# Rescheduling the leftover adaLN modulation steps between the mLSTM projections and its output projection

A Trainium2 kernel in Tile, reviewed for correctness before it was run.

## The reference

~~~python
import jax, jax.numpy as jnp
from jax import lax
import numpy as np
D_MODEL = 1024
BATCH = 1
SEQ = 512
DEPTH = 2
N_MIXERS = 2
N_MLSTM = (DEPTH + 1) // 2
N_HGRN = DEPTH // 2
CHUNK = 64
M_HEADS = 8
M_DV = D_MODEL // M_HEADS
M_DQK = M_DV // 2
M_QK = M_HEADS * M_DQK
M_V = M_HEADS * M_DV
M_PROJ = 2 * M_QK + 2 * M_V + 2 * M_HEADS
CONV_K = 4
IGATE_CAP = 15.0
HG_EXPAND = 128
HG_HEADS = D_MODEL // HG_EXPAND
HG_DK = HG_EXPAND
HG_DV = D_MODEL // HG_HEADS
HG_PROJ = 2 * HG_HEADS * HG_DK + 2 * D_MODEL
D_FF = 2816
N_EXPERTS = 8
TOP_K = 2
D_FF_EXPERT = D_FF // 2
EPS = 1e-6
NEG = -1e30
F_FLOOR = 1e-30
kernel_name = 'hybrid_mlstm_hgrn2_adaln_moe'
def rmsnorm(x, w):
    x32 = x.astype(jnp.float32)
    y = x32 * lax.rsqrt(jnp.mean(x32 * x32, axis=-1, keepdims=True) + EPS)
    return (y * w.astype(jnp.float32)).astype(x.dtype)
def head_rmsnorm(h, w):
    nh, dh = h.shape[1], h.shape[3]
    y = h * lax.rsqrt(jnp.mean(h * h, axis=-1, keepdims=True) + EPS)
    return y * w.astype(jnp.float32).reshape(1, nh, 1, dh)
def split_heads(a, nh):
    b, s, _ = a.shape
    return a.reshape(b, s, nh, -1).transpose(0, 2, 1, 3)
def merge_heads(a):
    b, h, s, d = a.shape
    return a.transpose(0, 2, 1, 3).reshape(b, s, h * d)
def to_chunks(a):
    b, h, s = a.shape[:3]
    return jnp.moveaxis(a.reshape((b, h, s // CHUNK, CHUNK) + a.shape[3:]), 2, 0)
def from_chunks(a):
    a = jnp.moveaxis(a, 0, 2)
    b, h, nc, l = a.shape[:4]
    return a.reshape((b, h, nc * l) + a.shape[4:])
def causal_conv(x, w, b):
    ch = x.shape[-1]
    y = lax.conv_general_dilated(x, w[:, None, :].astype(x.dtype), window_strides=(1,),
                                 padding=[(w.shape[0] - 1, 0)],
                                 dimension_numbers=('NWC', 'WIO', 'NWC'),
                                 feature_group_count=ch)
    return y + b.astype(x.dtype)
def mlstm_chunkwise(q, k, v, li, f_pre):
    bsz, nh, _, dk = q.shape
    dv = v.shape[-1]
    lf = jax.nn.log_sigmoid(f_pre)
    mask = jnp.tril(jnp.ones((CHUNK, CHUNK), dtype=bool))
    def step(carry, xs):
        c_st, n_st, m_st = carry
        qc, kc, vc, lic, lfc = xs
        b = jnp.cumsum(lfc, axis=-1)
        d = jnp.where(mask, b[..., :, None] - b[..., None, :] + lic[..., None, :], NEG)
        inter = b + m_st[..., None]
        m_t = jnp.maximum(inter, jnp.max(d, axis=-1))
        w_inter = jnp.exp(inter - m_t)
        s = jnp.einsum('bhtd,bhsd->bhts', qc, kc) * jnp.exp(d - m_t[..., None])
        num = (w_inter[..., None] * jnp.einsum('bhtd,bhdv->bhtv', qc, c_st)
               + jnp.einsum('bhts,bhsv->bhtv', s, vc))
        den = w_inter * jnp.einsum('bhtd,bhd->bht', qc, n_st) + jnp.sum(s, axis=-1)
        h = num / jnp.maximum(jnp.abs(den), jnp.exp(-m_t))[..., None]
        b_last = b[..., -1]
        dl = b_last[..., None] - b + lic
        m_new = jnp.maximum(b_last + m_st, jnp.max(dl, axis=-1))
        wk = jnp.exp(dl - m_new[..., None])
        decay = jnp.exp(b_last + m_st - m_new)
        c_new = decay[..., None, None] * c_st + jnp.einsum('bhs,bhsd,bhsv->bhdv', wk, kc, vc)
        n_new = decay[..., None] * n_st + jnp.einsum('bhs,bhsd->bhd', wk, kc)
        return (c_new, n_new, m_new), h
    init = (jnp.zeros((bsz, nh, dk, dv), jnp.float32),
            jnp.zeros((bsz, nh, dk), jnp.float32),
            jnp.zeros((bsz, nh), jnp.float32))
    _, hs = lax.scan(step, init, (to_chunks(q), to_chunks(k), to_chunks(v), to_chunks(li), to_chunks(lf)))
    return from_chunks(hs)
def hgrn2_chunkwise(q, k, log_f, v):
    bsz, nh, _, dk = q.shape
    dv = v.shape[-1]
    mask = jnp.tril(jnp.ones((CHUNK, CHUNK), dtype=bool))
    def step(s_st, xs):
        qc, kc, gc, vc = xs
        bc = jnp.cumsum(gc, axis=2)
        diff = bc[:, :, :, None, :] - bc[:, :, None, :, :]
        decay = jnp.exp(jnp.where(mask[:, :, None], diff, NEG))
        a = jnp.einsum('bhtd,bhsd,bhtsd->bhts', qc, kc, decay)
        o = (jnp.einsum('bhtd,bhdv->bhtv', qc * jnp.exp(bc), s_st)
             + jnp.einsum('bhts,bhsv->bhtv', a, vc))
        b_last = bc[:, :, -1]
        s_new = (jnp.exp(b_last)[..., None] * s_st
                 + jnp.einsum('bhsd,bhsv->bhdv', kc * jnp.exp(b_last[:, :, None] - bc), vc))
        return s_new, o
    init = jnp.zeros((bsz, nh, dk, dv), jnp.float32)
    _, os_ = lax.scan(step, init, (to_chunks(q), to_chunks(k), to_chunks(log_f), to_chunks(v)))
    return from_chunks(os_)
def mlstm_mixer(h, w_in, i_bias, f_bias, conv_w, conv_b, norm_w, w_out):
    proj = h @ w_in
    qk = jax.nn.silu(causal_conv(proj[..., :2 * M_QK], conv_w, conv_b))
    q = split_heads(qk[..., :M_QK], M_HEADS).astype(jnp.float32)
    k = split_heads(qk[..., M_QK:], M_HEADS).astype(jnp.float32) * (M_DQK ** -0.5)
    v = split_heads(proj[..., 2 * M_QK:2 * M_QK + M_V], M_HEADS).astype(jnp.float32)
    o = proj[..., 2 * M_QK + M_V:2 * M_QK + 2 * M_V]
    gates = proj[..., 2 * M_QK + 2 * M_V:].astype(jnp.float32)
    i_pre = gates[..., :M_HEADS] + i_bias.astype(jnp.float32)
    i_pre = IGATE_CAP * jnp.tanh(i_pre / IGATE_CAP)
    f_pre = gates[..., M_HEADS:] + f_bias.astype(jnp.float32)
    hh = mlstm_chunkwise(q, k, v, jnp.swapaxes(i_pre, 1, 2), jnp.swapaxes(f_pre, 1, 2))
    hh = merge_heads(head_rmsnorm(hh, norm_w)).astype(h.dtype) * jax.nn.sigmoid(o)
    return hh @ w_out
def hgrn2_mixer(h, w_in, lb, norm_w, w_out):
    proj = h @ w_in
    fd = HG_HEADS * HG_DK
    q = jax.nn.silu(proj[..., :fd]).astype(jnp.float32)
    f = proj[..., fd:2 * fd].astype(jnp.float32)
    i = proj[..., 2 * fd:2 * fd + D_MODEL].astype(jnp.float32)
    g = proj[..., 2 * fd + D_MODEL:]
    lb = lb.astype(jnp.float32)
    f_t = lb + (1.0 - lb) * jax.nn.sigmoid(f)
    log_f = jnp.log(jnp.maximum(f_t, F_FLOOR))
    k = (1.0 - lb) * jax.nn.sigmoid(-f)
    o = hgrn2_chunkwise(split_heads(q, HG_HEADS), split_heads(k, HG_HEADS),
                        split_heads(log_f, HG_HEADS), split_heads(i, HG_HEADS))
    o = merge_heads(head_rmsnorm(o, norm_w)).astype(h.dtype) * jax.nn.silu(g)
    return o @ w_out
def swiglu(t, wg, wu, wd):
    return (jax.nn.silu(t @ wg) * (t @ wu)) @ wd
def moe_swiglu(h, router_w, wg, wu, wd):
    bsz, s, d = h.shape
    t = h.reshape(bsz * s, d)
    logits = (t @ router_w).astype(jnp.float32)
    top_logits, top_idx = lax.top_k(logits, TOP_K)
    top_w = jax.nn.softmax(top_logits, axis=-1)
    gates = jnp.einsum('tk,tke->te', top_w, jax.nn.one_hot(top_idx, N_EXPERTS, dtype=jnp.float32)).astype(h.dtype)
    y = jnp.zeros_like(t)
    for e in range(N_EXPERTS):
        y = y + gates[:, e:e + 1] * swiglu(t, wg[e], wu[e], wd[e])
    return y.reshape(bsz, s, d)
def setup_inputs(seed: int = 0) -> dict:
    key = jax.random.key(seed)
    ks = iter(jax.random.split(key, 32))
    def nrm(shape, scale):
        return jax.random.normal(next(ks), shape, jnp.float32) * scale
    d = D_MODEL
    return {
        'x': nrm((BATCH, SEQ, d), 1.0),
        'c': nrm((BATCH, d), 1.0),
        'ada_w': nrm((DEPTH, d, 6 * d), 0.5 * d ** -0.5),
        'ada_b': nrm((DEPTH, 6 * d), 0.02),
        'norm1_w': 1.0 + nrm((DEPTH, d), 0.02),
        'norm2_w': 1.0 + nrm((DEPTH, d), 0.02),
        'final_norm_w': 1.0 + nrm((d,), 0.02),
        'm_w_in': nrm((N_MLSTM, d, M_PROJ), d ** -0.5),
        'm_i_bias': nrm((N_MLSTM, M_HEADS), 0.1),
        'm_f_bias': jnp.linspace(3.0, 6.0, M_HEADS, dtype=jnp.float32)[None, :] + nrm((N_MLSTM, M_HEADS), 0.1),
        'm_conv_w': nrm((N_MLSTM, CONV_K, 2 * M_QK), CONV_K ** -0.5),
        'm_conv_b': nrm((N_MLSTM, 2 * M_QK), 0.01),
        'm_norm_w': 1.0 + nrm((N_MLSTM, M_V), 0.02),
        'm_w_out': nrm((N_MLSTM, M_V, d), M_V ** -0.5),
        'h_w_in': nrm((N_HGRN, d, HG_PROJ), d ** -0.5),
        'h_lb_logits': nrm((N_HGRN, HG_HEADS * HG_DK), 0.5),
        'h_norm_w': 1.0 + nrm((N_HGRN, d), 0.02),
        'h_w_out': nrm((N_HGRN, d, d), d ** -0.5),
        'ffn_w_gate': nrm((N_MLSTM, d, D_FF), d ** -0.5),
        'ffn_w_up': nrm((N_MLSTM, d, D_FF), d ** -0.5),
        'ffn_w_down': nrm((N_MLSTM, D_FF, d), D_FF ** -0.5),
        'moe_router': nrm((N_HGRN, d, N_EXPERTS), d ** -0.5),
        'moe_w_gate': nrm((N_HGRN, N_EXPERTS, d, D_FF_EXPERT), d ** -0.5),
        'moe_w_up': nrm((N_HGRN, N_EXPERTS, d, D_FF_EXPERT), d ** -0.5),
        'moe_w_down': nrm((N_HGRN, N_EXPERTS, D_FF_EXPERT, d), D_FF_EXPERT ** -0.5),
    }
def reference(x, c, ada_w, ada_b, norm1_w, norm2_w, final_norm_w,
              m_w_in, m_i_bias, m_f_bias, m_conv_w, m_conv_b, m_norm_w, m_w_out,
              h_w_in, h_lb_logits, h_norm_w, h_w_out,
              ffn_w_gate, ffn_w_up, ffn_w_down,
              moe_router, moe_w_gate, moe_w_up, moe_w_down):
    cond = jax.nn.silu(c)
    gam = jax.nn.softmax(h_lb_logits.astype(jnp.float32), axis=0)
    lower_bounds = jnp.cumsum(gam, axis=0) - gam[:1]
    for layer in range(DEPTH):
        j = layer // N_MIXERS
        mod = (cond @ ada_w[layer] + ada_b[layer])[:, None, :]
        shift1, scale1, gate1, shift2, scale2, gate2 = jnp.split(mod, 6, axis=-1)
        hn = rmsnorm(x, norm1_w[layer]) * (1 + scale1) + shift1
        if layer % N_MIXERS == 0:
            y = mlstm_mixer(hn, m_w_in[j], m_i_bias[j], m_f_bias[j], m_conv_w[j], m_conv_b[j],
                            m_norm_w[j], m_w_out[j])
        else:
            y = hgrn2_mixer(hn, h_w_in[j], lower_bounds[j], h_norm_w[j], h_w_out[j])
        x = x + gate1 * y
        hn = rmsnorm(x, norm2_w[layer]) * (1 + scale2) + shift2
        if layer % 2 == 0:
            y = swiglu(hn, ffn_w_gate[j], ffn_w_up[j], ffn_w_down[j])
        else:
            y = moe_swiglu(hn, moe_router[j], moe_w_gate[j], moe_w_up[j], moe_w_down[j])
        x = x + gate2 * y
    return rmsnorm(x, final_norm_w)
_drawn_inputs = setup_inputs
def setup_inputs(seed=0):
    import zlib
    import numpy as np
    out = dict(_drawn_inputs(seed))
    spreads = {}
    factors = {'norm1_w': 5.102,
     'norm2_w': 3.244,
     'final_norm_w': 7.651,
     'm_i_bias': 8.0,
     'm_conv_b': 63.705,
     'm_norm_w': 7.907,
     'h_norm_w': 6.263}
    for name, (base, spread) in spreads.items():
        noise = np.random.default_rng([zlib.crc32(name.encode()), seed]).standard_normal(out[name].shape)
        drawn = base * np.exp(spread * noise) if base else spread * noise
        out[name] = __import__('jax').numpy.asarray(drawn.astype(out[name].dtype))
    for name, factor in factors.items():
        out[name] = (out[name] * factor).astype(out[name].dtype)
    return out
~~~

## The kernel before

This version passed the check below.

Parts that the change does not touch are left out, as marked.

~~~python
from contextlib import ExitStack
import numpy as np
import concourse.bacc as bacc
import concourse.bass as bass
import concourse.tile as tile
from concourse import mybir
from concourse.bass_utils import run_bass_kernel_spmd
F32 = mybir.dt.float32
F32R = mybir.dt.float32r
BF16 = mybir.dt.bfloat16
I32 = mybir.dt.int32
U32 = mybir.dt.uint32
AF = mybir.ActivationFunctionType
OP = mybir.AluOpType
AX = mybir.AxisListType
PSUM = bass.MemoryType.PSUM
DRAM = bass.MemoryType.DRAM
P = 128
D = 1024
T = 512
KT = D // P
NC = T // P
H = 8
DFF = 2816
FT = DFF // P
FE = 1408
ET = FE // P
NE = 8
EPS = 1e-6
RSQRT = (1595932665.0, (0.703952253, 1.68191391), (0.5, 1.5000003))
NEG = -1e30
F_FLOOR = 1e-30
H_ORDER = ("v0", "h2", "h4", "v1", "h6", "g0", "g4")
def _plan():
# ... lines 35 to 43 left out
    out_order = [(k, f) for k in k8 for f in range(4)] + [(k, f) for k in range(4) for f in range(4, 8)] + \
        [(k, f) for f in range(4, 8) for k in range(4, 8)]
    add("m_out", [("m_w_out", k, f) for k, f in out_order])
    for s in range(2):
        f0 = s * ET
# ... lines 49 to 65 left out
PLAN, AT = _plan()
NB = len(PLAN)
MB = KT * 2 * ET + KT * ET
assert NB % 8 == 0 and MB % 8 == 0
VEC = {}
# ... lines 71 to 75 left out
NVEC = _n
CAP = 152
NSLOT = NE * CAP
NROW = NSLOT + 2 * T
NY = NSLOT - CAP
# ... lines 81 to 112 left out
CONST, CC = _consts()
EARLY = 3
# ... lines 115 to 131 left out
class Weights:
# ... lines 133 to 139 left out
    def load(self, n):
        while self.next_load < min(n, len(self.plan)):
            src, s0, cnt = self.plan[self.next_load]
            pool = self.early.get(self.next_load) or self.raw[self.next_load % len(self.raw)]
            t = pool.tile([P, 2, 1024], F32, name=f"raw{self.next_load}", tag="raw")
# ... lines 145 to 149 left out
    def want(self, slot):
        nc, left = self.nc, []
        while self.next_slot < min(slot + 1, self.n_slots, self.freed + self.bufs):
# ... lines 153 to 156 left out
            hi = self.split.tile([P, 1024], F32R, name=f"whi{s}", tag="whi")
            lo = self.split.tile([P, 1024], F32R, name=f"wlo{s}", tag="wlo")
# ... lines 159 to 214 left out
class Plan:
    TABLES = {AF.Exp: ("exp_and_others", "natural_log_exp_and_others"), AF.Ln: ("natural_log", "natural_log_exp_and_others"),
# ... lines 217 to 261 left out
def weave(plan, main, sides, lanes, slack, backlog):
# ... lines 263 to 283 left out
    def force():
        fill()
        x = min(live, key=lambda x: (x[2], x[0]))
        step(x)
    for r in main:
# ... lines 289 to 301 left out
class Kernel:
    def __init__(self, nc, tc, ctx, a, dbg):
        self.nc, self.tc, self.ctx, self.a, self.dbg = Core(nc), tc, ctx, a, dbg
        nc = self.nc
        pool = lambda name, bufs, **kw: ctx.enter_context(tc.tile_pool(name=name, bufs=bufs, **kw))
# ... lines 307 to 316 left out
    def ps(self, name, shape=(P, 512), dt=F32):
        return self.pp.tile(list(shape), dt, name=name, tag="ps")
    def slot(self, name, shape=(P, 512), dt=F32):
        return self.big.tile(list(shape), dt, name=name, tag="big")
    def C(self, name, g="c"):
        return self.cst[g][:, CC[g, name]]
    def consts(self, g, pool, **kw):
        src = self.a["const_" + g]
        self.cst[g] = pool.tile([P, src.shape[1]], F32, name=f"cst_{g}", **kw)
# ... lines 326 to 329 left out
    def rsqrt(self, v, pool, name):
        V = self.nc.vector
        y, a = (pool.tile(list(v.shape), F32, name=f"{name}{i}", tag=f"{name}{i}") for i in "ya")
# ... lines 333 to 366 left out
    def setup(self):
        nc, a = self.nc, self.a
        c = self.const
        self.cond = self.adp.tile([P, D], F32, name="cond")
        nc.sync.dma_start(self.cond, self.a["c"].to_broadcast([P, D]))
        self.vec = c.tile([P, NVEC], F32, name="vec")
        nc.gpsimd.dma_start(self.vec, a["vec"])
        self.x = []
        for k in range(KT):
            t = self.xp.tile([P, T], F32, name=f"x{k}", tag="x")
# ... lines 377 to 380 left out
        self.one = c.tile([P, 1], F32, name="one")
        nc.vector.memset(self.one, 1.0)
        self.eps = c.tile([P, 1], F32, name="eps")
        nc.vector.memset(self.eps, EPS)
        self.mean = c.tile([P, P], F32, name="mean")
        nc.vector.memset(self.mean, 1.0 / D)
        self.mod = [c.tile([P, 6, 8], F32, name=f"mod{l}") for l in range(2)]
        self.A = [c.tile([P, 2, 8], F32, name=f"A{l}") for l in range(2)]
# ... lines 389 to 395 left out
    def ada_first(self, pool):
        nc = self.nc
        raws = {}
        AB, S = nc.scalar.activation, self.mod[0]
        b = pool.tile([P, KT], F32, name="ab", bufs=1)
        n1 = self.V("n1_0")
        nc.vector.scalar_tensor_tensor(b, self.bias(0, 1), 1.0, n1, op0=OP.add, op1=OP.mult)
        def load(d):
            if d < KT:
                raws[d] = pool.tile([P, 2, D], F32, name=f"ad{d}", tag="ad")
# ... lines 406 to 419 left out
    def ada_rest(self):
# ... lines 421 to 425 left out
        def load():
            for i in left if self.ada_room else ():
                pool = self.ada_room.pop(0)
                raws.append((pool.tile([P, D], F32, name=f"ar{i}", tag="ar", bufs=2), pool))
                nc.sync.dma_start(raws[-1][0], self.a["ada"][i])
                if not self.ada_room:
                    break
        load()
        yield
        for l, j in parts:
# ... lines 436 to 443 left out
            if j % 3 == 1:
                self.scale_of(l, j // 3)
    def ada(self, n=1):
        for _ in range(n):
            next(self.ada_g, None)
    def square(self, k):
# ... lines 450 to 452 left out
        sq = self.nrm.tile([P, T], F32, name="sq", tag="tmp" if k else "ssq", **({} if k else {"bufs": 1}))
# ... lines 454 to 460 left out
    def token_scale(self):
# ... lines 462 to 468 left out
        v = self.nrm.tile([P, NC], F32, name="ms", tag="ms", bufs=1)
        self.nc.vector.tensor_scalar(v, ps, EPS, None, op0=OP.add)
        self.rs = self.rsqrt(v, self.nrm, "rs")
    def norm(self, l, i, before=()):
# ... lines 473 to 476 left out
        rs = self.nrm.tile([P, T], F32, name="rs", tag="rs", bufs=1)
# ... lines 478 to 482 left out
        def s0(k):
            u[k] = self.nrm.tile([P, T], F32, name="u", tag="tmp")
            nc.vector.scalar_tensor_tensor(u[k], self.x[k], sc[:, k:k + 1], rs, op0=OP.mult, op1=OP.mult)
            his[k] = self.act.tile([P, T], F32R, name=f"hi{k}", tag="act")
            nc.scalar.activation(his[k], u[k], AF.Identity, bias=sh[:, k:k + 1])
        def s1(k):
            lo = self.act.tile([P, T], F32R, name=f"lo{k}", tag="act")
            nc.vector.scalar_tensor_tensor(lo, u[k], sh[:, k:k + 1], his[k].bitcast(F32), op0=OP.add, op1=OP.subtract)
            self.hn.append((his[k], lo))
        stages = [s1, s0, *before]
        n = len(stages) - 1
        for i in range(KT + n):
            for s, f in enumerate(stages):
                k = i - n + s
                if 0 <= k < KT:
                    f(k)
                    if s == 0:
                        yield k, self.hn[k]
    def resid(self, k, ps, l, j):
        self.nc.vector.scalar_tensor_tensor(self.x[k], ps, self.mod[l][:, j, k:k + 1], self.x[k],
                                            op0=OP.mult, op1=OP.add)
    def group_first(self, name, n, normed):
        accs = []
        b = AT[name]
        for k, x in normed:
            if k == 0:
                accs = [self.ps(f"{name}{j}") for j in range(n)]
            for j in range(n):
                self.mm3(accs[j], self.W.get(b), x, k == 0, k == KT - 1)
                b += 1
        return accs
    def tile_ws(self, b, xs, acc):
        n = len(xs)
        for k in range(n):
            self.mm3(acc, self.W.get(b + k), xs[k], k == 0, k == n - 1)
            if k % 2:
                yield
    def tile_tok(self, b, i, acc):
        mm = self.nc.tensor.matmul
        ts = slice(i * P, (i + 1) * P)
        for k in range(KT):
            hi, lo = self.W.get(b + 4 * k, 4, i == NC - 1)
            xh, xl = self.hn[k][0][:, ts], self.hn[k][1][:, ts]
            mm(acc, xh, hi, start=k == 0, stop=False)
            mm(acc, xh, lo, start=False, stop=False)
            mm(acc, xl, hi, start=False, stop=k == KT - 1)
            if k % 2:
                yield
    def out_proj(self, name, hh, l, side=lambda: None):
        b = AT[name]
        xs, accs = [], {}
        def mm(k, f):
            nonlocal b
            self.mm3(accs[f], self.W.get(b), xs[k], k == 0, k == KT - 1)
            b += 1
        def done(f):
            self.resid(f, accs.pop(f), l, 2)
            self.square(f)
        for f in range(4):
            accs[f] = self.ps(f"{name}{f}")
        for k in range(KT):
            x = next(hh)
            while x is None:
                yield "wait"
                x = next(hh)
            xs.append(x)
            for f in range(4):
                mm(k, f)
            yield
        for f in range(4):
            accs[4 + f] = self.ps(f"{name}{4 + f}")
            done(f)
        for k in range(4):
            for f in range(4, 8):
                mm(k, f)
        for f in range(4, 8):
            for k in range(4, KT):
                mm(k, f)
                side()
            done(f)
            yield
    def to_dmajor(self, tp, w, pool, name):
        tag = "act" if pool is self.act else "big"
        hi = pool.tile([P, T], F32R, name=f"yhi{name}", tag=tag)
        lo = pool.tile([P, T], F32R, name=f"ylo{name}", tag=tag)
        self.nc.scalar.activation(hi, tp, AF.Copy, scale=w)
        self.nc.vector.scalar_tensor_tensor(lo, tp, w, hi.bitcast(F32), op0=OP.mult, op1=OP.subtract)
        return hi, lo
    def mlstm(self):
        nc, tc = self.nc, self.tc
        V, S = nc.vector, nc.scalar
        ident = self.C("ident")
        with ExitStack() as ctx:
            one = ctx.enter_context(tc.tile_pool(name="one", bufs=1))
            self.consts("m", one)
            neg = self.C("neg", "m")
            R = one.tile([P, T], F32, name="R")
            nc.gpsimd.memset(R, 0.0)
            with tc.tile_pool(name="adf", bufs=6) as adf, tc.tile_pool(name="rawf", bufs=2) as rawf:
                self.W.early = {2: rawf, 3: rawf}
                a0 = self.ada_first(adf)
                S.activation(self.cond, self.cond, AF.Silu)
                for k in range(KT):
                    self.square(k)
                self.W.rush(2)
                accs = self.group_first("m_g0", 7, self.norm(0, 0, (a0,)))
            self.dump("hn0", [x for h in self.hn for x in h])
            self.big = ctx.enter_context(tc.tile_pool(name="big0", bufs=24))
            va_p = ctx.enter_context(tc.tile_pool(name="va", bufs=8))
            sm = ctx.enter_context(tc.tile_pool(name="sm", bufs=4))
            qk = {}
            def conv(f, ps):
                y = qk[f] = self.slot(f"qk{f}")
                cw = lambda j: self.V("cw", j * 8 + f)
                S.activation(y, ps, AF.Identity, scale=cw(3), bias=self.V("cb", f))
                for j in (1, 2, 3):
                    V.scalar_tensor_tensor(y[:, j:], ps[:, :T - j], cw(3 - j), y[:, j:], op0=OP.mult, op1=OP.add)
            def silu(f):
                S.activation(qk[f], qk[f], AF.Silu)
            g = accs[0]
            gb = self.V("gb")
            s8 = lambda name: self.slot(name)[0:8]
            ib = sm.tile([8, 1], F32, name="ib", tag="ib")
            th, li, z, az, lf, m, bc, w = (s8(n) for n in ("th", "li", "z", "az", "lf", "m", "bc", "w"))
# ... lines 607 to 612 left out
            cols = one.tile([P, NC, P], F32, name="cols")
            va, ys, og, hh, rsd, rows = {}, {}, {}, {}, {}, []
            ch = lambda t: t.rearrange("p (c t) -> p c t", t=P)
            def gates():
                S.activation(az, z, AF.Abs)
# ... lines 618 to 628 left out
                V.tensor_copy(w[:, 0:P], R[0:8, 0:P])
                V.tensor_tensor(ch(w[:, P:]), ch(R[0:8, P:]),
                                m[:, P - 1:T - P:P].unsqueeze(2).to_broadcast([8, NC - 1, P]), op=OP.add)
                V.tensor_sub(R[64:72], li, bc)
                yield
                S.activation(R[32:40], w, AF.Exp)
                S.activation(R[96:104], m, AF.Exp, scale=-1.0)
                nc.gpsimd.dma_start(self.GR[8:16], R[32:40])
                yield
                cp = self.ps("cp")
                for c in range(NC):
                    nc.tensor.transpose(cp[:, c * P:(c + 1) * P], R[:, c * P:(c + 1) * P], ident)
                yield
                V.tensor_copy(cols, cp.rearrange("p (c r) -> p c r", c=NC))
                rows.append(cols)
            todo = [(1, accs[3]), (5, accs[4]), (2, accs[5]), (6, accs[6])]
            def convs():
                for f in (0, 4):
                    silu(f)
                yield
                for n in range(3):
                    fs = [todo.pop(0) for _ in range(2)]
                    for f, ps in fs:
                        conv(f, ps)
                        yield
                    for f, _ in fs:
                        silu(f)
                    yield
            def main():
                for n, f in enumerate((3, 7)):
                    acc = self.ps(f"qk{f}")
                    yield from self.tile_ws(AT["m_qk"] + 8 * n, self.hn, acc)
                    todo.append((f, acc))
                    self.ada()
                for a in range(2):
                    for i in range(NC):
                        acc = self.ps(f"v{a}{i}")
                        yield from self.tile_tok(AT["m_v"] + 32 * a, i, acc)
                        t = va_p.tile([P, 4, P + 1], F32, name=f"va{a}{i}", tag="va")
                        S.activation(t[:, :, 0:P], acc.rearrange("p (h d) -> p h d", h=4), AF.Copy)
                        nc.gpsimd.memset(t[:, :, P:P + 1], 1.0)
                        va[a, i] = t
                        self.ada()
                for a in range(2):
                    for i in range(NC):
                        acc = self.ps(f"o{a}{i}")
                        yield from self.tile_tok(AT["m_o"] + 32 * a, i, acc)
                        t = og[a, i] = self.slot(f"og{a}{i}")
                        V.tensor_copy(t, acc)
                        self.ada(2)
                    for i in range(NC):
                        S.activation(og[a, i], og[a, i], AF.Sigmoid)
            def pair(p):
                q, k = qk[p], qk[4 + p]
                a, hl = p // 2, 2 * (p % 2)
                PT = []
                for s in range(2):
                    h = 2 * p + s
                    PT.append(self.slot(f"dt{h}"))
                    nc.gpsimd.dma_start(PT[s], self.GR[h:h + 1].to_broadcast([P, T]))
                wb = self.slot(f"wb{p}")
                for s in range(2):
                    h = 8 + 2 * p + s
                    nc.gpsimd.dma_start(wb[64 * s:64 * s + 64], self.GR[h:h + 1].to_broadcast([64, T]))
                for s in range(2):
                    nc.gpsimd.tensor_tensor(ch(PT[s]), ch(PT[s]), neg.unsqueeze(1).to_broadcast([P, NC, P]), op=OP.add)
                kp = self.ps(f"kp{p}")
                for c in range(NC):
                    nc.tensor.transpose(kp[:, c * P:(c + 1) * P], k[:, c * P:(c + 1) * P], ident)
                yield
                for s in range(2):
                    h = 2 * p + s
                    for c in range(NC):
                        S.activation(PT[s][:, c * P:(c + 1) * P], PT[s][:, c * P:(c + 1) * P], AF.Exp,
                                     bias=cols[:, c, 64 + h:65 + h])
                    yield
                kt = self.slot(f"kt{p}").rearrange("p (c s d) -> p c s d", c=NC, s=2)
                kpv = kp.rearrange("p (c s d) -> p c s d", c=NC, s=2)
                sps = [self.ps(f"S{2 * p + s}") for s in range(2)]
                for c in range(NC):
                    cs = slice(c * P, (c + 1) * P)
                    for s in range(2):
                        hs = slice(64 * s, 64 * s + 64)
                        nc.tensor.matmul(sps[s][:, cs], k[hs, cs], q[hs, cs], start=True, stop=True)
                for s in range(2):
                    wk = PT[s][:, P - 1::P].unsqueeze(2).to_broadcast([P, NC, 64])
                    V.scalar_tensor_tensor(kt[:, :, s, :], kpv[:, :, s, :], 0.125, wk, op0=OP.mult, op1=OP.mult)
                yield
                for s in range(2):
                    V.scalar_tensor_tensor(PT[s], sps[s], 0.125, PT[s], op0=OP.mult, op1=OP.mult)
                yield
                dec = sm.tile([P, NC], F32, name=f"dec{p}", tag="dec")
# ... lines 721 to 726 left out
                dn = sm.tile([P, NC, 2], F32, name=f"dn{p}", tag="dn")
                ssq = sm.tile([P, NC, 2], F32, name=f"ssqm{p}", tag="ssqm")
                def n0(c):
                    cs = slice(c * P, (c + 1) * P)
                    nu = nus[c] = self.ps(f"nu{p}{c}", (P, 2, P + 1))
                    if c < NC - 1:
                        cu = self.ps(f"cu{p}{c}", (P, P + 1))
                        new = st[c + 1] = sm.tile([P, 2, P + 1], F32, name=f"st{p}{c}", tag="st")
# ... lines 735 to 751 left out
                def n1(c):
                    nu = nus.pop(c)
                    if (a, c) not in ys:
                        ys[a, c] = self.slot(f"y{a}{c}")
                    y = ys[a, c][:, hl * P:(hl + 2) * P].rearrange("p (s d) -> p s d", s=2)
                    S.activation(y, nu[:, :, 0:P], AF.Copy)
                    V.scalar_tensor_tensor(dn[:, c], nu[:, :, P], -1.0, cols[:, c, 96 + 2 * p:98 + 2 * p],
                                           op0=OP.mult, op1=OP.max)
                    V.tensor_tensor(dn[:, c], dn[:, c], nu[:, :, P], op=OP.max)
                    sq = sm.tile([P, P], F32, name="sqm", tag="sqm", bufs=2)
                    for s in range(2):
                        S.activation(sq, y[:, s], AF.Square, accum_out=ssq[:, c, s:s + 1])
                for _ in skew(NC, n0, n1):
                    yield
                V.scalar_tensor_tensor(dn, dn, EPS, dn, op0=OP.mult, op1=OP.mult)
                V.scalar_tensor_tensor(dn, ssq, 1.0 / P, dn, op0=OP.mult, op1=OP.add)
                dn = self.rsqrt(dn, sm, "rsm")
                for s in range(2):
                    rsd[2 * p + s] = dn[:, :, s]
            def close(h):
                a, hl = h // 4, slice((h % 4) * P, (h % 4 + 1) * P)
                for c in range(NC):
                    y = ys[a, c][:, hl]
                    V.scalar_tensor_tensor(y, y, rsd[h][:, c:c + 1], og[a, c][:, hl], op0=OP.mult, op1=OP.mult)
                yield
                tp = self.ps(f"tph{h}")
                for c in range(NC):
                    nc.tensor.transpose(tp[:, c * P:(c + 1) * P], ys[a, c][:, hl], ident)
                yield
                hh[h] = self.to_dmajor(tp, self.V("mnw", h), self.big if h < 4 else self.act, f"h{h}")
            sides = [(lambda: True, gates()), (lambda: len(rows) > 0, convs())]
            sides += [(lambda p=p: 4 + p in qk and (0, 0) in va and len(rows) > 0, pair(p)) for p in range(4)]
            sides += [(lambda h=h: (h // 4, NC - 1) in og and h in rsd, close(h)) for h in range(4)]
            self.W.ahead = 4
            weave(nc.plan, main(), sides, 2, 0.0, 3.0)
            self.W.ahead = 3
            self.dump("y", [ys[a, c] for a in range(2) for c in range(NC)])
            def heads():
                todo = [close(h) for h in range(4, H)]
                for h in range(4):
                    for t in todo:
                        next(t, None)
                    yield hh[h]
                for h in range(4, H):
                    yield hh[h]
            for _ in self.out_proj("m_out", heads(), 0):
                pass
            self.dump("hh0", [x for h in range(H) for x in hh[h]])
    def ffn(self):
        nc, tc = self.nc, self.tc
        with ExitStack() as ctx:
            self.big = ctx.enter_context(tc.tile_pool(name="big1", bufs=30))
            self.ada_room += [ctx.enter_context(tc.tile_pool(name="adx", bufs=2))] * 2
            def swi(gp, up, f):
                g = self.slot(f"fg{f}")
                nc.scalar.activation(g, gp, AF.Silu)
                nc.vector.tensor_mul(g, g, up)
                hi, lo = self.slot(f"fhi{f}", dt=F32R), self.slot(f"flo{f}", dt=F32R)
                nc.scalar.activation(hi, g, AF.Copy)
                nc.vector.tensor_sub(lo, g, hi.bitcast(F32))
                return hi, lo
            def tile(b, xs, name):
                acc = self.ps(name)
                for _ in self.tile_ws(b, xs, acc):
                    pass
                return acc
            for s in range(2):
                h = []
                b = AT[f"f_in{s}"]
                if s == 0:
                    accs = self.group_first("f_in0", 4, self.norm(0, 1))
                    h = [swi(accs[0], accs[1], 0), swi(accs[2], accs[3], 1)]
                    b += 32
                while len(h) < ET:
                    f = len(h)
                    gp = tile(b, self.hn, f"fgp{s}{f}")
                    self.ada()
                    up = tile(b + 8, self.hn, f"fup{s}{f}")
                    self.ada()
                    b += 16
                    h.append(swi(gp, up, f))
                b = AT[f"f_down{s}"]
                for d in range(KT):
                    acc = tile(b + d * ET, h, f"fd{s}{d}")
                    self.resid(d, acc, 0, 5)
                    if s:
                        self.square(d)
                    self.ada()
            self.ada(100)
    def hgrn(self):
        nc, tc = self.nc, self.tc
        V, S = nc.vector, nc.scalar
        ident = self.C("ident")
        with ExitStack() as ctx:
            pool = lambda name, bufs: ctx.enter_context(tc.tile_pool(name=name, bufs=bufs))
            big, one, sm = pool("big2", 2), pool("one2", 1), pool("sm2", 4)
            new = lambda name, tag, bufs, shape=(P, 512): big.tile(list(shape), F32, name=name, tag=tag, bufs=bufs)
            self.consts("h", one)
            rm = self.C("rm", "h")
            lvm = one.tile([P, 7, 64], U32, name="lvm")
            self.consts("l", self.nrm, tag="tmp")
            V.tensor_copy(lvm, self.C("lv", "l").rearrange("p (l t) -> p l t", l=7))
            e = one.tile([P, 3, 8], F32, name="lbs")
# ... lines 855 to 861 left out
            lb, lb1 = e[:, 1], e[:, 2]
            QK, LF, Q1, v, g, hh = {}, {}, {}, {}, {}, {}
            def evac(n, qf):
                t = {}
# ... lines 866 to 891 left out
            def proj():
# ... lines 893 to 896 left out
                z = self.nrm.tile([P, T], F32, name="zero", tag="tmp")
# ... lines 898 to 929 left out
            def gated(hs):
                for h in hs:
                    S.activation(g[h], g[h], AF.Silu)
                for h in hs:
                    if h in hh:
                        V.tensor_mul(hh[h], hh[h], g[h])
                    on.add(h)
            def sel(qk, h):
                return bass.AP(tensor=qk.tensor, offset=qk.offset,
                               ap=[list(qk.ap[0]), [2 * h, T // (2 * h)], [h + T, 2], [1, h]])
            def core(h):
# ... lines 941 to 947 left out
                eb = sm.tile([P, NC], F32, name="eb", tag="eb")
# ... lines 949 to 955 left out
                A = new("A", "A", 3)
# ... lines 957 to 971 left out
                def l0(i):
# ... lines 973 to 977 left out
                    E = Es[i] = self.nrm.tile([P, T], F32, name=f"E{n}", tag="tmp")
                    b4, e4 = split(bc, n), split(E, n)
                    mid = b4[:, :, 0, n - 1:n].to_broadcast([P, T // (2 * n), n])
                    V.tensor_tensor(e4[:, :, 1], b4[:, :, 1], mid, op=OP.subtract)
                    V.tensor_tensor(e4[:, :, 0], mid, b4[:, :, 0], op=OP.subtract)
                    S.activation(E, E, AF.Exp)
                def l1_(i):
                    n = levels[i][1]
                    if n > 1:
                        M = Ms[i] = new(f"M{n}", "M", 3)
# ... lines 988 to 1016 left out
                for c in range(NC):
# ... lines 1018 to 1025 left out
                    if c < NC - 1:
                        n = sm.tile([P, P], F32, name="St", tag="St")
# ... lines 1028 to 1033 left out
                ssq = sm.tile([P, NC], F32, name="ssqh", tag="ssqh")
# ... lines 1035 to 1050 left out
                t = hh[h] = self.xp.tile([P, T], F32, name=f"hh{h}", tag="x")
# ... lines 1052 to 1055 left out
            def heads():
                for h in range(H):
                    while h not in hh or h not in on:
                        yield None
                    hi = self.act.tile([P, T], F32R, name=f"hhi{h}", tag="act")
                    lo = self.act.tile([P, T], F32R, name=f"hlo{h}", tag="act")
                    S.activation(hi, hh[h], AF.Copy)
                    V.tensor_sub(lo, hh[h], hi.bitcast(F32))
                    self.x[h] = self.xp.tile([P, T], F32, name=f"xr{h}", tag="x")
                    nc.gpsimd.dma_start(self.x[h], self.X[h])
                    yield hi, lo
            out = self.out_proj("h_out", heads(), 1, lambda: next(self.side, None))
            def main():
                yield from proj()
# ... lines 1070 to 1073 left out
            done, on = {-2, -1}, set()
            weave(nc.plan, main(), [(lambda h=h: h in LF, core(h)) for h in range(H)], 3, -0.3, 3.0)
            return out
    def router(self):
# ... lines 1078 to 1083 left out
    def pre_route(self, pool, lps, xt):
# ... lines 1085 to 1104 left out
        def evac(i, j):
            xt[i][j] = self.act.tile([P, 512], F32, name=f"xt{i}{j}", tag="act")
# ... lines 1107 to 1118 left out
        for k in range(4, KT):
# ... lines 1120 to 1122 left out
            if k == KT - 2:
                self.lgs = pool.tile([NE, T], F32, name="lgs")
# ... lines 1125 to 1133 left out
        for i in range(NC):
            for j in range(2):
                zt[i][j] = self.act.tile([P, 512], F32, name=f"zt{i}{j}", tag="act")
                nc.scalar.activation(zt[i][j], xt[i][j], AF.Copy, scale=self.rs[:, i:i + 1])
        self.zt = zt
    def route(self, pool, lps, xt):
        nc, tc = self.nc, self.tc
        V, S = nc.vector, nc.scalar
        n3 = [P, NC, NE]
        t = lambda name, dt=F32, shape=n3: pool.tile(list(shape), dt, name=name)
# ... lines 1144 to 1173 left out
        def picks(e, i, w):
            t = self.nrm.tile([P, T], F32, name=f"pick{e}{i}", tag=("tmp", "rs")[i == 3], **({"bufs": 1} if i == 3 else {}))[:, :CAP]
# ... lines 1176 to 1215 left out
        def rest(sl, ok, gate):
# ... lines 1217 to 1248 left out
            return g, r, n_over
        self.last_rows = lambda i: picks(NE - 1, i, mask[:, i, NE - 1:NE])
        return pick, rest, *spread()
    def moe(self, out, stop):
        nc, tc = self.nc, self.tc
        V, S = nc.vector, nc.scalar
        with ExitStack() as ctx:
            pool = lambda name, bufs: ctx.enter_context(tc.tile_pool(name=name, bufs=bufs))
            rp = pool("rp", 1)
            self.consts("r", rp)
            self.fw = rp.tile([P, 2, 512], F32, name="fw")
            nc.gpsimd.dma_start(self.fw.rearrange("p j c -> p (j c)"), self.a["fnw"].to_broadcast([P, D]))
            self.sel = [rp.tile([n, T], F32R, name=f"sel{n}") for n in (P, CAP - P)]
            self.bef = rp.tile([P, P], BF16, name="bef")
            nc.gpsimd.tensor_copy(self.bef, self.C("before", "r"))
            self.one_b = rp.tile([P, P], BF16, name="one_b")
            nc.gpsimd.memset(self.one_b, 1.0)
            lps = self.ps("lps", (P, NC, NE))
            xt = [[None, None] for _ in range(NC)]
            self.side = self.pre_route(rp, lps, xt)
            for _ in out:
                pass
            self.dump("x3", self.x)
            if stop == "hgrn":
                return
            for _ in self.side:
                pass
            pick, rest, *slots = self.route(rp, lps, xt)
            with ExitStack() as ctx:
                pools = [ctx.enter_context(tc.tile_pool(name=n, bufs=2)) for n in ("xe", "he", "wk", "rawm")]
                self.W.raw.append(pools.pop())
                self.W.loads = 3
                g, r, n_over = self.experts(*pools, xt, pick, lambda: rest(*slots))
            self.finish(xt, g, r)
            n = nc.values_load(n_over, min_val=0, max_val=2 * T)
# ... lines 1284 to 1286 left out
    def overflow(self, xt):
        nc, tc = self.nc, self.tc
        V, S = nc.vector, nc.scalar
# ... lines 1290 to 1292 left out
        with tc.tile_pool(name="ov", bufs=1) as op:
            hn = [op.tile([P, T], F32, name=f"ohn{k}") for k in range(KT)]
# ... lines 1295 to 1299 left out
            with tc.For_i(0, NE, 1) as e:
                gm = op.tile([P, NC], F32, name="ogm")
                nc.sync.dma_start(gm, self.GM[bass.ds(e, 1)].rearrange("e p i -> p (e i)"))
                hs = []
                for f in range(ET):
                    w = op.tile([P, 2, KT, P], F32, name=f"ow{f}", tag="ow")
# ... lines 1306 to 1311 left out
                    h = op.tile([P, T], F32, name=f"oh{f}")
# ... lines 1313 to 1315 left out
                for d in range(KT):
                    if d % 4 == 0:
                        s0 = d * ET // KT
                        w = op.tile([P, 6, KT * P], F32, name=f"owd{d}", tag="owd")
# ... lines 1320 to 1325 left out
                    y = op.tile([P, T], F32, name=f"oy{d}", tag="oy")
# ... lines 1327 to 1333 left out
    def experts(self, xp, hp, wk, xt, pick, rest):
        nc, W = self.nc, self.W
        V, S = nc.vector, nc.scalar
# ... lines 1337 to 1339 left out
        def fetch(e):
            rows[e] = [[self.xp.tile([P, T], F32, name=f"xr{q}{j}{e}", tag="x")[:HC] for j in range(2)]
# ... lines 1342 to 1346 left out
        def place(e):
            xs[e] = xp.tile([P, KT, 2, CAP], F32R, name=f"x{e}", tag="x")
        def turn(e, k0, kn):
# ... lines 1350 to 1361 left out
            def t0():
                nonlocal t
                t = wk.tile([P, 3, CAP], F32, name=f"xm{e}{k0}", tag="xm", bufs=1)[:, :kn]
# ... lines 1365 to 1375 left out
        def act(e, f, gu):
            t = hp.tile([P, 2, CAP], F32, name=f"t{e}{f}", tag="t", bufs=4)
            h = hs[e, f] = hp.tile([P, 2, CAP], F32R, name=f"h{e}{f}", tag="h", bufs=ET + EARLY + 2)
# ... lines 1379 to 1393 left out
        def down(e, d, yp):
# ... lines 1395 to 1397 left out
            if dd == 0:
                ys[e, j] = (wk.tile([P, 4 * CAP], F32, name=f"y{e}{j}", tag="y", bufs=2), self.ps(f"yp{e}{j}"),
                            self.ps(f"yq{e}{j}", (R2, 512) if final else (4 * R2, P)))
            if d == 0:
                ys[e] = [wk.tile([P, 2, 512], F32, name=f"yt0{e}", tag="yt0", bufs=1),
                         wk.tile([4 * R2, 2, P], F32, name=f"yt1{e}", tag="yt1", bufs=1)]
            (y4, *tp), yt = ys[e, j], ys[e]
            y = wk.tile([P, CAP], F32, name=f"y{e}{d}", tag="yd", bufs=2)
# ... lines 1406 to 1417 left out
            def b3():
                if final:
                    for q, n in enumerate((P, R2)):
                        hi, lo = (self.xp.tile([P, T], F32R, name=f"ly{x}{q}", tag="x")[:n] for x in "hl")
# ... lines 1422 to 1445 left out
        def add(i, j):
            for c in range(2):
                y = self.xp.tile([P, T], F32, name=f"yg{i}{j}{c}", tag="x")
                nc.gpsimd.indirect_dma_start(out=y, out_offset=None, in_=self.Y[j],
                                             in_offset=bass.IndirectOffsetOnAxis(ap=r["else"][:, c, i:i + 1], axis=0))
                W.at(3 + c, lambda y=y, c=c: V.scalar_tensor_tensor(xt[i][j], y, g["else"][:, c, i:i + 1], xt[i][j],
                                                                    op0=OP.mult, op1=OP.add))
        b = AT["moe"]
# ... lines 1454 to 1497 left out
    def finish(self, xt, g, r):
        nc, tc = self.nc, self.tc
        V, S = nc.vector, nc.scalar
        with tc.tile_pool(name="fin", bufs=4) as fp:
            ssq = fp.tile([P, 2, NC], F32, name="zs", bufs=1)
            zr = fp.tile([P, NC], F32, name="zr", bufs=1)
            o = [fp.tile([P, 2, 512], F32, name=f"o{i}", tag="o") for i in range(NC)]
            ys = [self.xp.tile([P, T], F32, name=f"yl{i}", tag="x") for i in range(NC)]
# ... lines 1506 to 1520 left out
            def f1(n):
                v = fp.tile([P, 2], F32, name=f"fv{n}", tag="fv")
# ... lines 1523 to 1527 left out
    def norm_out(self, xt):
        nc, tc = self.nc, self.tc
        with tc.tile_pool(name="fin2", bufs=2) as fp:
            for i in range(NC):
                ssq = fp.tile([P, 2], F32, name=f"os{i}", tag="os")
                v = fp.tile([P, 1], F32, name=f"ov{i}", tag="ov")
                o = fp.tile([P, 2, 512], F32, name=f"oo{i}", tag="oo")
# ... lines 1535 to 1540 left out
    def run(self, stop=None):
        tc, nc = self.tc, self.nc
        self.XG = [self.dram.tile([NROW, 512], F32, name=f"XG{j}") for j in range(2)]
        self.Y = [self.dram.tile([NY, 512], F32, name=f"Y{j}") for j in range(2)]
        self.YL = self.dram.tile([CAP, 512], F32, name="YL")
        self.X = self.dram.tile([KT, P, T], F32, name="X")
        self.GM = self.dram.tile([NE, P, NC], F32, name="GM")
        self.GR = self.dram.tile([16, T], F32, name="GR")
        self.ctx.enter_context(tc.manual_schedule())
        with tc.tile_pool(name="adp", bufs=1) as self.adp:
# ... lines 1551 to 1560 left out
        with tc.tile_pool(name="rt", bufs=1) as rt:
            self.rw, self.rwa = (rt.tile([P, KT, NE], F32, name=n) for n in ("rw", "rwa"))
            self.rwb = rt.tile([P, NE], F32, name="rwb")
            nc.gpsimd.dma_start(self.rw, self.a["router"])
            self.moe(self.hgrn(), stop)
def _pack(inp):
    f = lambda n: np.asarray(inp[n])
    m_in = f("m_w_in")[0]
    gates = np.zeros((D, P), np.float32)
# ... lines 1570 to 1577 left out
    for i, (n, k, c) in enumerate(PLAN):
        w[i // 8, :, i % 8, :] = mats[n][k * P:(k + 1) * P, c * P:(c + 1) * P]
    blk = lambda a: a.reshape(NE, a.shape[1] // P, P, a.shape[2] // P, P)
    gu = np.stack([blk(f("moe_w_gate")[0]), blk(f("moe_w_up")[0])], 1)
    gu = gu.transpose(0, 4, 1, 2, 3, 5).reshape(NE, -1, P, P)
    dn = blk(f("moe_w_down")[0]).transpose(0, 3, 1, 2, 4).reshape(NE, -1, P, P)
    moe = np.concatenate([gu, dn], 1).reshape(NE * MB // 8, 8, P, P).transpose(0, 2, 1, 3)
    col = lambda v: v.reshape(-1, P).T
    gb = np.zeros((P, 1), np.float32)
    gb[0:8, 0] = f("m_i_bias")[0]
    gb[32:40, 0] = f("m_f_bias")[0]
    vec = np.concatenate([
        col(f("ada_b")[0]), col(f("ada_b")[1]), col(f("norm1_w")[0]), col(f("norm1_w")[1]),
        col(f("norm2_w")[0]), col(f("norm2_w")[1]), col(f("m_conv_w")[0].reshape(-1)), col(f("m_conv_b")[0]),
        col(f("m_norm_w")[0]), col(f("h_lb_logits")[0]), col(f("h_norm_w")[0]), gb], 1)
    ada = f("ada_w")
    a0 = ada[0][:, 0:2048].reshape(D, 2, KT, P).transpose(2, 3, 1, 0)
    ar = np.concatenate([ada[0].reshape(D, 6, D)[:, 2:], ada[1].reshape(D, 6, D)], 1)
    ar = ar.transpose(1, 2, 0).reshape(80, P, D)
    return {
        "w": w.reshape(NB // 8, P, 1024), "moe": moe.reshape(-1, P, 1024), "vec": vec, **CONST,
        "x": f("x")[0].T.reshape(KT, P, T).transpose(1, 0, 2), "ada0": a0, "ada": ar, "c": f("c"),
        "router": f("moe_router")[0].reshape(KT, P, NE).transpose(1, 0, 2), "fnw": f("final_norm_w")[None],
    }
def _program(arrays, dbg=(), stop=None):
    nc = bacc.Bacc("TRN2", target_bir_lowering=False, num_devices=1)
    a = {n: nc.dram_tensor(f"in_{n}", v.shape, F32, kind="ExternalInput").ap() for n, v in arrays.items()}
    a["out"] = nc.dram_tensor("out_0", [T, D], F32, kind="ExternalOutput").ap()
    d = {n: nc.dram_tensor(f"dbg_{n}", [P, w], F32, kind="ExternalOutput").ap() for n, w in dbg}
# ... lines 1607 to 1616 left out
~~~

## The change

The change takes adaLN modulation work out of the busiest stretch of the mLSTM mixer, where the v and o projections share the engines with the attention pairs. Only the first two token tiles of each v and o half still advance the `ada` generator. The steps taken out move into the output projection: a few while the last four heads are handed over, and four through a new `mid` hook between the late matmul groups. Gate, shift and scale for the rest of layer 0 should be ready when the FFN normalises.

~~~diff
--- before.py
+++ after.py
@@ -527,9 +527,9 @@
             mm(acc, xh, lo, start=False, stop=False)
             mm(acc, xl, hi, start=False, stop=k == KT - 1)
             if k % 2:
                 yield
-    def out_proj(self, name, hh, l, side=lambda: None):
+    def out_proj(self, name, hh, l, side=lambda: None, mid=lambda: None):
         b = AT[name]
         xs, accs = [], {}
         def mm(k, f):
             nonlocal b
@@ -554,8 +554,9 @@
             done(f)
         for k in range(4):
             for f in range(4, 8):
                 mm(k, f)
+            mid()
         for f in range(4, 8):
             for k in range(4, KT):
                 mm(k, f)
                 side()
@@ -667,16 +668,18 @@
                         t = va_p.tile([P, 4, P + 1], F32, name=f"va{a}{i}", tag="va")
                         S.activation(t[:, :, 0:P], acc.rearrange("p (h d) -> p h d", h=4), AF.Copy)
                         nc.gpsimd.memset(t[:, :, P:P + 1], 1.0)
                         va[a, i] = t
-                        self.ada()
+                        if i < 2:
+                            self.ada()
                 for a in range(2):
                     for i in range(NC):
                         acc = self.ps(f"o{a}{i}")
                         yield from self.tile_tok(AT["m_o"] + 32 * a, i, acc)
                         t = og[a, i] = self.slot(f"og{a}{i}")
                         V.tensor_copy(t, acc)
-                        self.ada(2)
+                        if i < 2:
+                            self.ada(2)
                     for i in range(NC):
                         S.activation(og[a, i], og[a, i], AF.Sigmoid)
             def pair(p):
                 q, k = qk[p], qk[4 + p]
@@ -792,10 +795,11 @@
                     for t in todo:
                         next(t, None)
                     yield hh[h]
                 for h in range(4, H):
+                    self.ada(2 if h < 6 else 1)
                     yield hh[h]
-            for _ in self.out_proj("m_out", heads(), 0):
+            for _ in self.out_proj("m_out", heads(), 0, mid=self.ada):
                 pass
             self.dump("hh0", [x for h in range(H) for x in hh[h]])
     def ffn(self):
         nc, tc = self.nc, self.tc
~~~

## The check

The check is the build for the chip, then a run in the instruction-level simulator with its race detector on. The run must end, and the outputs must be finite and agree with the reference within bounds. The ways it can end:

A. it passes
B. a data race: two accesses to the same memory (SBUF, PSUM or DRAM) that nothing orders, a PSUM bank conflict among them
C. a semaphore race: a wait that different increments can meet, or an increment or clear that is not ordered with a wait and can change what the wait sees
D. deadlock or hang: instructions wait on each other for ever, whether the build finds the cycle, the simulator stops, or the run times out
E. NaN or inf turns up in an output or on the way
F. wrong values: finite, but they differ from the reference by more than the check allows
G. a read of memory that was never written or still holds another tile's data, or an access out of bounds
H. the build refuses the kernel: no space, an operand or instruction that the hardware rules do not allow, or a check of the builder such as low-precision accumulation
I. the chip stops the program with an error

## The review, before the run

The edit changes no operand, tile shape or matmul. It changes only when `next(self.ada_g, None)` runs, so the main question is whether each modulation vector is produced before its reader is traced.

**Call counts before the FFN.**
- Before: 2 (`qk` tiles) + 8 (v) + 8·2 (o) = 26.
- After, in `main()`: 2 + 2·2 + 2·2·2 = 14.
- After, in `heads()`: 2+2+1+1 = 6 for h = 4..7.
- After, through `mid()`: one per k in `range(4)` = 4.
- The new total is 24, two fewer than before. Using `ada(2)` for all four heads would have kept 26.

**What 24 calls buy.** `parts` covers layer 0 j = 2..5, then layer 1; the 80 packed rows are 10 parts of 8. The FFN's `self.norm(0, 1)` needs shift2 (j=3) and scale2 (j=4), so 24 blocks must be complete. It also needs `self.scale_of(0, 1)`, which presumably fills `A[0][:, 1]`.

The generator opens with `load()` then `yield`, so its first `next` only starts DMAs. `if j % 3 == 1: self.scale_of(l, j // 3)` comes after the part's blocks, with no yield behind it.

If the hidden block loop yields after each block, which the leading `yield` suggests, the count is 1 load call + 24 block calls + 1 call to run the tail = 26. The old schedule met that exactly. With 24 calls, only blocks 0..22 are done. Block (j=4, k=7) and `scale_of(0, 1)` are still pending.

**Who reads it next.** `ffn()` starts with `group_first("f_in0", 4, self.norm(0, 1))`. Its `s0` uses `sc[:, k:k + 1]` before the first FFN `self.ada()`. Tile orders a read after writes already traced; it cannot supply a write traced later. The half of `A[0]` for norm2 would then be read unwritten, and the simulator holds NaN there.

One priming call elsewhere would finish block 23 but still leave the tail pending under that yield placement. Safety needs two hidden advances, or one together with a yield arrangement that runs the tail with the last block. No visible line shows either.

**Checked and found safe.**
- gate1 (j=2): needs about 10 calls including load and tail. `main()` gives 14, so `resid(f, ..., l, 2)` is covered.
- shift2 (j=3): blocks 8..15 and their tail are done by call 18.
- gate2 (j=5): 24 + 18 calls precede the first `resid(d, acc, 0, 5)`, and about 34 are needed.
- Layer 1: `self.ada(100)` drains the generator before `hgrn()`.
- `ar` slots: `ada_room` limits the tiles in flight. Loads recycle a room in trace order, so moving calls adds no live tile and no visible slot cycle.
- PSUM: the packed `ada` rows are [P, D] and `cond` is broadcast to [P, D], which suggests a free-axis dot product. The eight `out_proj` accumulators keep their flags and order.
- `mid` defaults to a no-op, so the hgrn call to `out_proj` is unchanged. `mid=self.ada` calls with n=1.
- Semaphores and races: the moved operations still use tracked tiles; no manual semaphore is touched.
- Numerics: the arithmetic is unchanged where producers precede consumers.

**Least trusted place.** The total number of generator advances between the mixer's start and `self.norm(0, 1)`: 24 matches the block count but leaves nothing for the load-only step or the trailing `scale_of`. The doubt that remains is the unseen yield placement and any unseen priming. If it fails, the first symptom is an uninitialised read, which may instead be reported as NaN.

Chances: A 0.34, B 0.01, C 0.01, D 0.03, E 0.21, F 0.03, G 0.35, H 0.01, I 0.01.

Forecast: G.

## The result

The version read memory that it had not written, or went out of bounds.

~~~text
RuntimeError: Attempt to read data for sbuf tensor A0_121 (id: 22) accessed memory that's uninitialized
~~~

## The repair

A later version passed the same check. Against the failing version:

~~~diff
--- before.py
+++ after.py
@@ -790,19 +790,19 @@
             self.W.ahead = 3
             self.dump("y", [ys[a, c] for a in range(2) for c in range(NC)])
             def heads():
                 todo = [close(h) for h in range(4, H)]
                 for h in range(4):
                     for t in todo:
                         next(t, None)
                     yield hh[h]
                 for h in range(4, H):
-                    self.ada(2 if h < 6 else 1)
+                    self.ada(2)
                     yield hh[h]
             for _ in self.out_proj("m_out", heads(), 0, mid=self.ada):
                 pass
             self.dump("hh0", [x for h in range(H) for x in hh[h]])
     def ffn(self):
         nc, tc = self.nc, self.tc
         with ExitStack() as ctx:
             self.big = ctx.enter_context(tc.tile_pool(name="big1", bufs=30))
             self.ada_room += [ctx.enter_context(tc.tile_pool(name="adx", bufs=2))] * 2
~~~

## Why

**The fault.** The `ada` generator is advanced by hand, and the FFN norm needs what it has produced so far. The change removed more advances before that norm than it added.

Advances visible before `ffn()`:

| Place | Before | Failing | Repaired |
|---|---|---|---|
| `qk` tiles | 2 | 2 | 2 |
| v tiles | 8 | 4 | 4 |
| o tiles, `self.ada(2)` | 16 | 8 | 8 |
| `heads()`, h = 4..7 | 0 | 2+2+1+1 = 6 | 8 |
| `mid()`, k = 0..3 | 0 | 4 | 4 |
| Total | 26 | 24 | 26 |

The two `if i < 2:` guards remove 4 + 8 = 12 advances. `heads()` and `mid` give back 10.

The tensor in the message, `A0_121`, carries the name of `self.A[0]`, allocated as `[P, 2, 8]` with `name=f"A{l}"`. Its second half serves norm2, and the evident visible writer is `self.scale_of(l, j // 3)` with l = 0, j = 4. That call is the tail of the part j = 4.

Layer 0 parts j = 2, 3, 4 are 24 blocks of the packed rows. The generator also opens with `load()` and a bare `yield`, so its first advance computes no block. If the loop yields after each block, the tail runs on advance 1 + 24 + 1 = 26. On that count the old code reached it exactly, and the failing version stopped two short.

`ffn()` then consumes all of `self.norm(0, 1)` inside `group_first("f_in0", 4, ...)`. Each `s0(k)` reads `sc[:, k:k + 1]`. The next `self.ada()` stands after that, in `while len(h) < ET`. The read is therefore traced before the missing write. Tile orders a read after writes already traced, so here it can only place the late write behind the read. The simulator meets a column of `A[0]` that nothing has written.

**The repair.** `self.ada(2)` replaces `self.ada(2 if h < 6 else 1)`. It adds one advance each for h = 6 and h = 7 and restores 26. Both are traced before `out_proj` ends, so `scale_of(0, 1)` precedes the norm. This supplies the missing producer; it does not merely quiet the check. The guards, the `mid` parameter and the `mid()` call all stay in the passing version, so none of them is wrong in itself. Only the total was.

**Not settled.** The generator's loop body and the lines that set `sc` are left out. Whether 25 advances would do was not run. The message does not say which column was read first. It also does not show whether block (j = 4, k = 7) was pending too, or only the tail.

## On a chip

Yes, by the code: the norm would scale the FFN input by whatever bytes lie in the unwritten half of `A[0]`, and the real values would be written only afterwards, so wrong or non-finite results are to be expected without any error. What unwritten SBUF holds on a chip is stated by nothing shown, and no chip run is shown.

## The review in hindsight

The review was right, both in the letter and in the tensor. The deciding step was to total the advances on both sides, 26 against 24, and then set that total against what the consumer needs: "1 load call + 24 block calls + 1 call to run the tail = 26. The old schedule met that exactly." Comparing 24 with the 24 blocks alone would have suggested a pass.

It also located the first reader, `self.norm(0, 1)`, ahead of the first FFN `self.ada()`, and noted that Tile "cannot supply a write traced later". Its remark that `ada(2)` for all four heads keeps 26 is the repair.

It left A almost level with G because the yield placement, and any priming elsewhere, was not visible. That doubt was fair. It expected block (j=4, k=7) to be pending as well, and the message neither confirms nor denies this.

## What to carry to other kernels

When work is driven by a generator advanced at scattered points, moving those points can change the program, not only its timing. Total the advances before each consumer, before and after the move. Count setup steps that end in a bare `yield` and tail work behind the last one. Tile orders a read only after writes already traced, so a producer moved behind its consumer leaves that read without its data: an unwritten read here, but an old value, with no such message, where an earlier write to the same tile stands.
